# A change to a kernel

A Trainium2 kernel in Tile. Each change is traced through the code before it is run; then its result is given, and at the end why.

## The inputs

From the reference program:

~~~python
D_MODEL = 1024
BATCH = 1
SEQ = 256
DEPTH = 1
MEM_LEN = 256
CONV_W = 512
CONV_WIDTH = 3
ATT_HEADS = 8
ATT_DH = 64
ATT_W = ATT_HEADS * ATT_DH
MOBA_BLOCK = 256
MOBA_TOPK = 3
Q_CHUNK = 16
MEM_HEADS = 4
MEM_DH = 128
MEM_W = MEM_HEADS * MEM_DH
NUM_BUCKETS = 32
MAX_EXACT = NUM_BUCKETS // 2
MAX_DISTANCE = 1024
D_FF = 2816
FFN_CONV_WIDTH = 3
N_BRANCHES = 3
RMS_EPS = 1e-6
NEG = -1e30
IN_SPLITS = [CONV_W, CONV_W, CONV_W, ATT_W, ATT_W, ATT_W, MEM_W, D_MODEL, D_MODEL, D_MODEL]
IN_COLS = sum(IN_SPLITS)
IN_OFFSETS = list(np.cumsum(IN_SPLITS)[:-1])
kernel_name = "hybrid_conv_moba_mem_gated_block"
_drawn_inputs = setup_inputs
def setup_inputs(seed: int = 0) -> dict:
    key = jax.random.key(seed)
    ks = jax.random.split(key, 20)
    def nrm(k, shape, scale):
        return jax.random.normal(k, shape, jnp.float32) * scale
    def gain(k):
        return 1.0 + nrm(k, (DEPTH, D_MODEL), 0.05)
    return {
        "x": nrm(ks[0], (BATCH, SEQ, D_MODEL), 1.0),
        "mem": nrm(ks[1], (BATCH, MEM_LEN, D_MODEL), 1.0),
        "rel_bias": nrm(ks[2], (NUM_BUCKETS, ATT_HEADS), 0.5),
        "g_pre_mix": gain(ks[3]),
        "g_post_mix": gain(ks[4]),
        "g_pre_ffn": gain(ks[5]),
        "g_post_ffn": gain(ks[6]),
        "g_mem": gain(ks[7]),
        "w_in": nrm(ks[8], (DEPTH, D_MODEL, IN_COLS), D_MODEL ** -0.5),
        "b_gate": nrm(ks[9], (DEPTH, N_BRANCHES * D_MODEL), 0.01),
        "conv_mix_w": nrm(ks[10], (DEPTH, CONV_WIDTH, CONV_W), CONV_WIDTH ** -0.5),
        "w_conv_out": nrm(ks[11], (DEPTH, CONV_W, D_MODEL), CONV_W ** -0.5),
        "w_attn_out": nrm(ks[12], (DEPTH, ATT_W, D_MODEL), ATT_W ** -0.5),
        "w_mem_kv": nrm(ks[13], (DEPTH, D_MODEL, 2 * MEM_W), D_MODEL ** -0.5),
        "w_mem_out": nrm(ks[14], (DEPTH, MEM_W, D_MODEL), MEM_W ** -0.5),
        "w_out": nrm(ks[15], (DEPTH, D_MODEL, D_MODEL), D_MODEL ** -0.5),
        "w_up": nrm(ks[16], (DEPTH, D_MODEL, 2 * D_FF), D_MODEL ** -0.5),
        "ffn_conv_w": nrm(ks[17], (DEPTH, FFN_CONV_WIDTH, 2 * D_FF), FFN_CONV_WIDTH ** -0.5),
        "ffn_conv_b": nrm(ks[18], (DEPTH, 2 * D_FF), 0.01),
        "w_down": nrm(ks[19], (DEPTH, D_FF, D_MODEL), D_FF ** -0.5),
    }
def setup_inputs(seed=0):
    import zlib
    import numpy as np
    out = dict(_drawn_inputs(seed))
    spreads = {}
    factors = {'g_mem': 8.0, 'b_gate': 8.0, 'ffn_conv_b': 6.877, 'rel_bias': 4.922}
    for name, (base, spread) in spreads.items():
        noise = np.random.default_rng([zlib.crc32(name.encode()), seed]).standard_normal(out[name].shape)
        drawn = base * np.exp(spread * noise) if base else spread * noise
        out[name] = __import__('jax').numpy.asarray(drawn.astype(out[name].dtype))
    for name, factor in factors.items():
        out[name] = (out[name] * factor).astype(out[name].dtype)
    return out
~~~

## The kernel

This version passes the check below. Lines that stand in the diff are not repeated here, as marked.

~~~python
import math
from contextlib import ExitStack
import numpy as np
import concourse.bass as bass
import concourse.tile as tile
from concourse import mybir
from concourse._compat import with_exitstack
# ... lines 8 to 13 stand in the diff
PSUM = bass.MemoryType.PSUM
P = 128
D = 1024
S = 256
KT = D // P
NT = S // P
H = 8
DH = 64
HM = 4
CW = 512
DFF = 2816
NFB = DFF // P
NB = 32
# ... lines 27 to 32 stand in the diff
    nf = np.maximum(n, NB // 2).astype(np.float32)
    large = NB // 2 + (np.log(nf / np.float32(NB // 2)) / np.float32(math.log(1024 / (NB // 2)))
                       * np.float32(NB - NB // 2)).astype(np.int32)
    bucket = np.where(n < NB // 2, n, np.minimum(large, NB - 1))
    table = np.zeros((NB + 1, TOEP), np.float32)
    table[bucket, np.arange(TOEP)] = 1.0
    table[:, dist < 0] = 0.0
    table[NB, dist < 0] = NEG
    return table
@with_exitstack
def trunk(ctx, tc, x, mem, rel_bias, g_pre_mix, g_post_mix, g_pre_ffn, g_post_ffn, g_mem, w_in, b_gate,
          conv_mix_w, w_conv_out, w_attn_out, w_mem_kv, w_mem_out, w_out, w_up, ffn_conv_w, ffn_conv_b,
          w_down, buckets, out):
    nc = tc.nc
    const = ctx.enter_context(tc.tile_pool(name="const", bufs=1))
    sb = ctx.enter_context(tc.tile_pool(name="sb", bufs=1))
    wp = ctx.enter_context(tc.tile_pool(name="wp", bufs=1))
    wk = ctx.enter_context(tc.tile_pool(name="wk", bufs=2))
    ps = ctx.enter_context(tc.tile_pool(name="ps", bufs=4, space=PSUM))
    dr = ctx.enter_context(tc.tile_pool(name="dr", bufs=1, space=bass.MemoryType.DRAM))
    def f32(ap):
        return ap.bitcast(F32)
    def bank(name="mm"):
# ... lines 56 to 208 stand in the diff
    nc.vector.tensor_copy(brow, pb[:H, :TOEP])
    bd = dr.tile([H, P, TOEP], F32, name="bd")
    nc.gpsimd.dma_start(bd, brow[:, None, :].broadcast_to([H, P, TOEP]))
# ... lines 212 to 376 stand in the diff
            fs.append(up(c))
        if c == 0:
# ... lines 379 to 402 stand in the diff
          "ffn_conv_b", "w_down")
def kernel(**inputs):
    import concourse.bacc as bacc
    from concourse.bass_utils import run_bass_kernel_spmd
    nc = bacc.Bacc("TRN2", target_bir_lowering=False, num_devices=1)
    arrays, args = {}, []
    for name in _NAMES + ("buckets",):
        if name == "buckets":
            a = rel_bucket_table()
        else:
            a = np.asarray(inputs[name])
            if name not in _FLAT and name != "rel_bias":
                a = a[0]
        a = np.ascontiguousarray(a)
        arrays[f"in_{name}_dram"] = a
        args.append(nc.dram_tensor(f"in_{name}_dram", a.shape, mybir.dt.from_np(a.dtype), kind="ExternalInput").ap())
    out = nc.dram_tensor("out_0_dram", (S, D), F32, kind="ExternalOutput").ap()
    with tile.TileContext(nc) as tc:
        trunk(tc, *args, out)
    r = run_bass_kernel_spmd(nc, [arrays], core_ids=[0])
    return r.results[0]["out_0_dram"].reshape(1, S, D)
~~~

## The check

Each version is built for the chip and then run in the instruction-level simulator with its race detector on. The run must end, and the outputs must be finite and agree with the reference within bounds. A version can fail by a data race, a semaphore race, a deadlock, NaN or inf, wrong values, a read of memory that it has not written, or a refusal by the build. The simulator fills memory that was never written with NaN and refuses most reads of bytes that still belong to an earlier tile. Tile gives a tile its slot at its first write; tiles of one tag take their slots in the order in which the code first writes them, while other ready work may be reordered; a deadlock over slots is found when the kernel is built. The race detector takes semaphore waits and drains, with what follows from them, as order. Queue order serves between TensorE's matmuls and transposes, except in the row-tile case below; on another engine it does not order a compute instruction's write after an earlier compute instruction's read, whatever the distance. It also counts as data races, when nothing orders them, two engines on one PSUM bank and 32-partition quadrant, reads included; two matmuls from different row tiles of one tiling mode into one bank and quadrant; and two Pool instructions in which different Q7 cores both read or both write the same 16 partitions, the cores being counted from each operand's start partition. A wait on an engine's compute instruction covers its earlier compute instructions. Most reads of SBUF or PSUM bytes last written under another tensor's name are refused, padding included.

## Change 1, to the kernel above

~~~diff
--- before.py
+++ after.py
@@ -8,6 +8,7 @@
 from concourse.masks import make_identity
 F32 = mybir.dt.float32
 F32R = mybir.dt.float32r
+BF16 = mybir.dt.bfloat16
 AF = mybir.ActivationFunctionType
 ALU = mybir.AluOpType
 AX = mybir.AxisListType
@@ -27,6 +28,8 @@
 NEG = -1e30
 EPS = 1e-6
 TOEP = 384
+WARM = 14
+YB = 6
 def rel_bucket_table():
     dist = 255 - np.arange(TOEP)
     n = np.maximum(dist, 0)
@@ -56,153 +59,244 @@
         return ps.tile([P, 512], F32, tag="mm", name=name, bufs=4)
     def acc(name):
         return ps.tile([P, D], F32, tag="acc", name=name, bufs=2)
-    xs, mems = [], []
     x_sb = sb.tile([P, NT, D], F32, tag="x", name="x_sb")
     m_sb = sb.tile([P, NT, D], F32, tag="E", name="m_sb")
-    for t in range(NT):
-        nc.sync.dma_start(m_sb[:, t], mem[t * P:(t + 1) * P, :])
-    rows = const.tile([64, P], F32, name="rows")
+    def load_tokens(dst, src, c):
+        nc.sync.dma_start(dst[:, :, c:c + 512], src[:, c:c + 512].rearrange("(t p) c -> p t c", p=P))
+    load_tokens(m_sb, mem, 0)
+    misc = sb.tile([P, 1024], F32, tag="z", name="misc")
+    rows, rows2, bk = misc[:64, :P], misc[:, P:3 * P].rearrange("p (a b) -> p a b", b=P), misc[:NB + 1, 512:512 + TOEP]
     r0 = 0
-    for name, src, n in (("gm", g_mem, 8), ("gp", g_pre_mix, 8), ("gf", g_pre_ffn, 8), ("bg", b_gate, 24),
-                         ("cw", conv_mix_w, 12)):
+    for src, n in ((g_mem, 8), (g_pre_mix, 8), (g_pre_ffn, 8), (b_gate, 24), (conv_mix_w, 12)):
         nc.scalar.dma_start(rows[r0:r0 + n, :], src.rearrange("a (n p) -> (a n) p", p=P))
         r0 += n
-    for t in range(NT):
-        nc.scalar.dma_start(x_sb[:, t], x[t * P:(t + 1) * P, :])
-    rows2 = const.tile([P, 2, P], F32, name="rows2")
     nc.gpsimd.dma_start(rows2[:88, 0], ffn_conv_w[0:2, :].rearrange("a (n p) -> (a n) p", p=P))
     nc.gpsimd.dma_start(rows2[:44, 1], ffn_conv_w[2:3, :].rearrange("a (n p) -> (a n) p", p=P))
     nc.gpsimd.dma_start(rows2[44:88, 1], ffn_conv_b.rearrange("a (n p) -> (a n) p", p=P))
     rb = const.tile([NB + 1, H], F32, name="rb")
+    warm = wk.tile([P, 512], BF16, tag="junk", name="warm", bufs=1)
+    ident = const.tile([P, P], F32, name="ident")
+    ones = const.tile([P, P], F32, name="ones")
+    mhalf = const.tile([P, 1], F32, name="mhalf")
+    nc.vector.memset(warm, 0.0)
+    nc.vector.memset(ones, 1.0)
+    nc.vector.memset(mhalf, -0.5)
     nc.vector.memset(rb, 1.0)
+    make_identity(nc, ident)
     nc.gpsimd.dma_start(rb[:NB], rel_bias)
-    bk = const.tile([NB + 1, TOEP], F32, name="bk")
     nc.gpsimd.dma_start(bk, buckets)
-    ident = const.tile([P, P], F32, name="ident")
-    make_identity(nc, ident)
-    mhalf = const.tile([P, 1], F32, name="mhalf")
-    nc.vector.memset(mhalf, -0.5)
-    def load(view, shape):
-        raw = wp.tile([P, 2048], F32, tag="raw", name="raw", bufs=4)
-        v = raw[:, :shape[0] * shape[1]].rearrange("p (a b) -> p a b", b=shape[1])
-        nc.sync.dma_start(v, view)
-        return v
-    def split(v, kt, n):
-        hi = wp.tile([P, 1024], F32R, tag="wh", name="wh", bufs=5).rearrange("p (a b) -> p a b", b=n)
-        lo = wp.tile([P, 1024], F32R, tag="wl", name="wl", bufs=5).rearrange("p (a b) -> p a b", b=n)
-        nc.scalar.activation(hi, v, AF.Copy)
-        nc.vector.tensor_tensor(lo, v, f32(hi), ALU.subtract)
-        return hi, lo
-    def cols(w, c0, n, kt=KT):
-        per = min(2048 // kt, n)
-        for c in range(c0, c0 + n, per):
-            v = load(w[:, c:c + per].rearrange("(k p) c -> p k c", p=P), (kt, per))
-            for b in range(0, per, 1024 // kt):
-                hi, lo = split(v[:, :, b:b + 1024 // kt], kt, 1024 // kt)
-                for j in range(0, 1024 // kt, P):
-                    yield hi[:, :, j:j + P], lo[:, :, j:j + P]
-    def ktiles(w, c0, n):
+    NCH = DFF // 256
+    grans, pieces = [], []
+    def plan_cols(w, c0, n):
         kt = w.shape[0] // P
-        per = 2048 // n
-        for k in range(0, kt, per):
-            v = load(w[k * P:(k + per) * P, c0:c0 + n].rearrange("(k p) c -> p k c", p=P), (per, n))
-            for b in range(0, per, 1024 // n):
-                hi, lo = split(v[:, b:b + 1024 // n], 1024 // n, n)
-                for j in range(1024 // n):
-                    yield hi[:, j], lo[:, j]
-    def mm_cols(dst, wh, wl, ah, al, kt=KT):
+        step = 1024 // kt
+        for c in range(c0, c0 + n, 256):
+            m = min(256, n)
+            grans.append((w[:, c:c + m].rearrange("(k p) c -> p k c", p=P), kt, m))
+            for b in range(0, m, step):
+                pieces.append((len(grans) - 1, slice(0, kt), slice(b, b + step)))
+    def plan_ktiles(w, c0, n, per=None):
+        per = per or 2048 // n
+        step = 1024 // n
+        for k in range(0, w.shape[0] // P, per):
+            grans.append((w[k * P:(k + per) * P, c0:c0 + n].rearrange("(k p) c -> p k c", p=P), per, n))
+            for b in range(0, per, step):
+                pieces.append((len(grans) - 1, slice(b, b + step), slice(0, n)))
+    plan_ktiles(w_mem_kv, 512, 512, 2)
+    plan_cols(w_mem_kv, 0, 512)
+    plan_ktiles(w_in, 2560, 512)
+    for c0 in (1536, 2048, 3072, 512, 1024, 0):
+        plan_cols(w_in, c0, 512)
+    merges = ["g00 y00 g01 g02 y01", "g10 y10 g11 y11 g12 y02 y12"]
+    merges += [f"g{q}0 y{q}0 g{q}1 y{q}1 g{q}2 y{q}2" for q in (2, 3)]
+    merges = [(m[0], int(m[1]), int(m[2])) for m in " ".join(merges).split()]
+    for what, q, n in merges:
+        if what == "g":
+            plan_cols(w_in, 3584 + n * D + q * 256, 256)
+        else:
+            plan_cols((w_conv_out, w_attn_out, w_mem_out)[n], q * 256, 256)
+    plan_ktiles(w_out, 0, D)
+    downs = []
+    for c in range(NCH + 1):
+        if c < NCH:
+            plan_cols(w_up, DFF + c * 256, 256)
+            plan_cols(w_up, c * 256, 256)
+        if c:
+            plan_ktiles(w_down[(c - 1) * 256:c * 256], 0, D)
+    RAWS, PARTS, AHEAD = 3, 5, 3
+    raws, parts = [], []
+    used, freed = 0, 0
+    def load_until(n):
+        while len(raws) < min(n, len(grans)):
+            view, a, b = grans[len(raws)]
+            raw = wp.tile([P, 2048], F32, tag="raw", name="raw", bufs=RAWS)
+            v = raw[:, :a * b].rearrange("p (a b) -> p a b", b=b)
+            nc.sync.dma_start(v, view)
+            raws.append(v)
+    def split_until(n):
+        while len(parts) < min(n, len(pieces), freed + PARTS):
+            g, ra, rb_ = pieces[len(parts)]
+            load_until(g + RAWS)
+            v = raws[g][:, ra, rb_]
+            n_ = v.shape[2]
+            hi = wp.tile([P, 1024], F32R, tag="wh", name="wh", bufs=PARTS).rearrange("p (a b) -> p a b", b=n_)
+            lo = wp.tile([P, 1024], F32R, tag="wl", name="wl", bufs=PARTS).rearrange("p (a b) -> p a b", b=n_)
+            nc.scalar.activation(hi, v, AF.Copy)
+            nc.vector.tensor_tensor(lo, v, f32(hi), ALU.subtract)
+            parts.append((hi, lo))
+    def weights(hold=False):
+        nonlocal used, freed
+        if not hold:
+            freed = used
+        split_until(used + 1 + AHEAD)
+        used += 1
+        return parts[used - 1]
+    def mm_cols(dst, wh, wl, ah, al):
+        kt = wh.shape[1]
         for k in range(kt):
             nc.tensor.matmul(dst, wh[:, k], ah[:, k], start=(k == 0), stop=False)
             nc.tensor.matmul(dst, wh[:, k], al[:, k], start=False, stop=False)
             nc.tensor.matmul(dst, wl[:, k], ah[:, k], start=False, stop=(k == kt - 1))
     def mm_ktile(dsts, wh, wl, ah, al, first, last):
-        n = len(dsts)
-        for i, d in enumerate(dsts):
-            nc.tensor.matmul(d, ah, wh[:, i * 512:(i + 1) * 512], start=first, stop=False)
-        for i, d in enumerate(dsts):
-            nc.tensor.matmul(d, ah, wl[:, i * 512:(i + 1) * 512], start=False, stop=False)
-        for i, d in enumerate(dsts):
-            nc.tensor.matmul(d, al, wh[:, i * 512:(i + 1) * 512], start=False, stop=last)
+        for a, w in ((ah, wh), (ah, wl), (al, wh)):
+            for d, c in dsts:
+                nc.tensor.matmul(d, a, w[:, c:c + 512], start=(first and w is wh and a is ah),
+                                 stop=(last and a is al))
+    def mm3(dst, a, b, first=True, last=True):
+        for n, (i, j) in enumerate(((0, 0), (0, 1), (1, 0))):
+            nc.tensor.matmul(dst, a[i], b[j], start=(first and n == 0), stop=(last and n == 2))
     def hilo(hi, lo, src, scale=1.0):
         nc.scalar.activation(hi, src, AF.Copy, scale=scale)
         if isinstance(scale, float) and scale == 1.0:
             nc.vector.tensor_tensor(lo, src, f32(hi), ALU.subtract)
         else:
             nc.vector.scalar_tensor_tensor(lo, src, scale, f32(hi), op0=ALU.mult, op1=ALU.subtract)
-    def rstd_of(src, name):
-        junk = wk.tile([P, D], F32, tag="pT", name="junk")
-        ss = wk.tile([P, 1], F32, tag="ss", name="ss", bufs=4)
-        nc.scalar.activation(junk, src, AF.Square, accum_out=ss)
-        ms = wk.tile([P, 1], F32, tag="ms", name="ms", bufs=4)
-        nc.vector.tensor_scalar(ms, ss, 1.0 / D, EPS, op0=ALU.mult, op1=ALU.add)
-        r = wk.tile([P, 1], F32, tag="r", name=name, bufs=4)
+    def small(name, n=1):
+        return wk.tile([P, n], F32, tag=f"small{n}", name=name, bufs=8)
+    def square(src, ss):
+        junk = wk.tile([P, 512], F32, tag="junk", name="junk", bufs=1)
+        nc.scalar.activation(junk[:, :src.shape[-1]], src, AF.Square, scale=D ** -0.5, accum_out=ss)
+    def rstd_of(parts_, name):
+        ms = small("ms")
+        if len(parts_) == 2:
+            nc.vector.tensor_scalar(ms, parts_[0], parts_[1], EPS, op0=ALU.add, op1=ALU.add)
+        else:
+            nc.vector.tensor_scalar(ms, parts_[0], EPS, None, op0=ALU.add)
+        r = small(name)
         nc.gpsimd.tensor_tensor(r, ms, mhalf, op=ALU.pow)
         return r
+    def rstd_full(src, name):
+        ss = small("ss", 2)
+        for i in range(2):
+            square(src[:, i * 512:(i + 1) * 512], ss[:, i:i + 1])
+        return rstd_of([ss[:, 0:1], ss[:, 1:2]], name)
+    def spread(rs, name):
+        dg = wk.tile([P, NT, P], F32, tag="dg", name="dg", bufs=1)
+        for t in range(NT):
+            nc.vector.tensor_scalar_mul(dg[:, t], ident, rs[t])
+        p = bank("sp")
+        for t in range(NT):
+            nc.tensor.matmul(p[:, t * P:(t + 1) * P], ones, dg[:, t], start=True, stop=True)
+        r = const.tile([P, S], F32, name=name)
+        nc.vector.tensor_copy(r, p[:, :S])
+        return r
+    def two(p):
+        return p.rearrange("p (b s) -> p b s", s=S)
+    def twice(r):
+        return r[:, None, :].broadcast_to([P, 2, S])
+    def tok(t):
+        return slice(t * P, (t + 1) * P)
+    def transpose_pair(dst, src, g, k):
+        p = bank("tp")
+        for kk in range(2):
+            for t in range(NT):
+                nc.tensor.transpose(p[:, kk * S + t * P:kk * S + (t + 1) * P],
+                                    src[:, t, (k + kk) * P:(k + kk + 1) * P], ident)
+        for kk in range(2):
+            hilo(dst[:, 0, k + kk], dst[:, 1, k + kk], p[:, kk * S:(kk + 1) * S], g[:, k + kk:k + kk + 1])
+    def blocks(nb, a, evac):
+        p, wh, wl = None, None, None
+        for b in range(nb):
+            if wh is None:
+                wh, wl = weights()
+                at = 0
+            if b % 2 == 0:
+                p = bank("ft")
+            mm_cols(p[:, (b % 2) * S:(b % 2 + 1) * S], wh[:, :, at:at + P], wl[:, :, at:at + P], a[:, 0], a[:, 1])
+            at += P
+            if at == wh.shape[2]:
+                wh = None
+            if b % 2:
+                evac(b - 1, p)
+            yield
+    def run(gen):
+        for _ in gen:
+            pass
+    def to_parts(dst, scale=1.0):
+        return lambda b, p: hilo(dst[:, 0, b:b + 2], dst[:, 1, b:b + 2], two(p), scale)
+    load_until(1)
+    load_tokens(m_sb, mem, 512)
+    load_until(2)
+    pw = bank("pw")
+    for _ in range(WARM):
+        nc.tensor.matmul(pw, warm[:, :P], warm, start=True, stop=True)
+    par = const.tile([P, 60], F32, name="par")
     pt = bank("pt")
     nc.tensor.transpose(pt[:, :60], rows[:60, :], ident[:60, :60])
-    par = const.tile([P, 60], F32, name="par")
     nc.vector.tensor_copy(par, pt[:, :60])
     gm, gp, gf, bg, cw = par[:, 0:8], par[:, 8:16], par[:, 16:24], par[:, 24:48], par[:, 48:60]
     bgh = const.tile([P, 24], F32, name="bgh")
+    memT = sb.tile([P, 2, KT, S], F32R, tag="A", name="memT")
+    mv = sb.tile([P, 2, NT, CW], F32R, tag="E", name="mv")
+    pv = acc("pmv")
+    for k in range(0, KT, 2):
+        transpose_pair(memT, m_sb, gm, k)
+        wh, wl = weights()
+        for j in range(2):
+            for t in range(NT):
+                mm_ktile([(pv[:, t * 512:(t + 1) * 512], 0)], wh[:, j], wl[:, j], memT[:, 0, k + j, tok(t)],
+                         memT[:, 1, k + j, tok(t)], k + j == 0, k + j == KT - 1)
+        if k == 2:
+            load_tokens(x_sb, x, 0)
+            load_tokens(x_sb, x, 512)
+    rm = [rstd_full(m_sb[:, t], "rm") for t in range(NT)]
     nc.vector.tensor_scalar_mul(bgh, bg, 0.5)
-    fw = const.tile([P, 2, 4 * NFB], F32, name="fw")
-    for i in range(2):
-        pt = bank("pt")
-        nc.tensor.transpose(pt[:, :88], rows2[:88, i], ident[:88, :88])
-        nc.vector.tensor_copy(fw[:, i], pt[:, :88])
-    def transposed(src, g, tag, name):
-        dst = sb.tile([P, 2, KT, S], F32R, tag=tag, name=name)
-        for k in range(0, KT, 2):
-            p = bank("tp")
-            for kk in range(2):
-                for t in range(NT):
-                    nc.tensor.transpose(p[:, kk * S + t * P:kk * S + (t + 1) * P],
-                                        src[t][:, (k + kk) * P:(k + kk + 1) * P], ident)
-            for kk in range(2):
-                hilo(dst[:, 0, k + kk], dst[:, 1, k + kk], p[:, kk * S:(kk + 1) * S], g[:, k + kk:k + kk + 1])
-        return dst[:, 0], dst[:, 1]
-    def normed(dst, src, name):
-        for t in range(NT):
-            nc.vector.tensor_scalar_mul(dst[:, t], src[:, t], rstd_of(src[:, t], f"{name}{t}"))
-        return [dst[:, t] for t in range(NT)]
-    mh, ml = transposed(normed(m_sb, m_sb, "rm"), gm, "A", "memT")
-    mv = sb.tile([P, 2, NT, CW], F32R, tag="E", name="mv")
-    pv = [bank("pmv0"), bank("pmv1")]
-    for k, (wh, wl) in enumerate(ktiles(w_mem_kv, 512, 512)):
-        for t in range(NT):
-            mm_ktile([pv[t]], wh, wl, mh[:, k, t * P:(t + 1) * P], ml[:, k, t * P:(t + 1) * P], k == 0, k == KT - 1)
     for t in range(NT):
-        hilo(mv[:, 0, t], mv[:, 1, t], pv[t])
-    def features(w, c0, nb, ah, al, kt, evac):
-        p = None
-        for b, (wh, wl) in enumerate(cols(w, c0, nb * P, kt)):
-            if b % 2 == 0:
-                p = bank("ft")
-            mm_cols(p[:, (b % 2) * S:(b % 2 + 1) * S], wh, wl, ah, al, kt)
-            if b % 2:
-                evac(b - 1, p)
-    def to_parts(dst, scale=1.0):
-        def evac(b, p):
-            hilo(dst[:, 0, b:b + 2], dst[:, 1, b:b + 2], p.rearrange("p (b s) -> p b s", s=S), scale)
-        return evac
+        hilo(mv[:, 0, t], mv[:, 1, t], pv[:, t * 512:(t + 1) * 512], rm[t])
+    rms = spread(rm, "rms")
     mk = sb.tile([P, 2, HM, S], F32R, tag="mk", name="mk")
-    features(w_mem_kv, 0, 4, mh, ml, KT, to_parts(mk))
+    def mk_evac(b, p):
+        y = wk.tile([P, 2, S], F32, tag="y", name="y", bufs=YB)
+        nc.vector.tensor_tensor(y, two(p), twice(rms), ALU.mult)
+        hilo(mk[:, 0, b:b + 2], mk[:, 1, b:b + 2], y)
+    gen = blocks(4, memT, mk_evac)
+    next(gen)
     xn = sb.tile([P, NT, D], F32, tag="G", name="xn")
-    hh, hl = transposed(normed(xn, x_sb, "rx"), gp, "B", "hT")
+    for t in range(NT):
+        nc.vector.tensor_scalar_mul(xn[:, t], x_sb[:, t], rstd_full(x_sb[:, t], "rx"))
+    next(gen)
+    hT = sb.tile([P, 2, KT, S], F32R, tag="B", name="hT")
+    for k in range(0, KT, 4):
+        for kk in range(k, k + 4, 2):
+            transpose_pair(hT, xn, gp, kk)
+        next(gen, None)
+    run(gen)
     vp = sb.tile([P, 2, NT, H, P], F32R, tag="A", name="vp")
     nc.gpsimd.memset(f32(vp), 0.0)
-    pv = [bank("pv0"), bank("pv1")]
-    for k, (wh, wl) in enumerate(ktiles(w_in, 2560, 512)):
-        for t in range(NT):
-            mm_ktile([pv[t]], wh, wl, hh[:, k, t * P:(t + 1) * P], hl[:, k, t * P:(t + 1) * P], k == 0, k == KT - 1)
+    pv = acc("pv")
+    for k in range(0, KT, 2):
+        wh, wl = weights()
+        for j in range(2):
+            for t in range(NT):
+                mm_ktile([(pv[:, t * 512:(t + 1) * 512], 0)], wh[:, j], wl[:, j], hT[:, 0, k + j, tok(t)],
+                         hT[:, 1, k + j, tok(t)], k + j == 0, k + j == KT - 1)
     for t in range(NT):
         for j in range(2):
-            src = pv[t].rearrange("p (h j d) -> p h j d", j=2, d=DH)[:, :, j]
+            src = pv[:, t * 512:(t + 1) * 512].rearrange("p (h j d) -> p h j d", j=2, d=DH)[:, :, j]
             hilo(vp[:, 0, t, j::2, j * DH:(j + 1) * DH], vp[:, 1, t, j::2, j * DH:(j + 1) * DH], src)
     qk = sb.tile([P, 2, 2, 4, S], F32R, tag="C", name="qk")
     qT, kT = qk[:, 0], qk[:, 1]
-    features(w_in, 1536, 4, hh, hl, KT, to_parts(qT, DH ** -0.5))
-    features(w_in, 2048, 4, hh, hl, KT, to_parts(kT))
+    run(blocks(4, hT, to_parts(qT, DH ** -0.5)))
     pb = bank("pb")
     nc.tensor.matmul(pb[:H, :TOEP], rb, bk, start=True, stop=True)
     brow = wk.tile([H, TOEP], F32, tag="e", name="brow", bufs=3)
@@ -212,165 +306,198 @@
     bias = sb.tile([P, H, S], F32, tag="bias", name="bias")
     nc.gpsimd.dma_start(bias, bass.AP(tensor=bd.tensor, offset=bd.offset + 127,
                                       ap=[[TOEP - 1, P], [P * TOEP, H], [1, S]]))
+    run(blocks(4, hT, to_parts(kT)))
+    fw = const.tile([P, 2, 4 * NFB], F32, name="fw")
+    for i in range(2):
+        pt = bank("pt")
+        nc.tensor.transpose(pt[:, :88], rows2[:88, i], ident[:88, :88])
+        nc.vector.tensor_copy(fw[:, i], pt[:, :88])
+    qm = sb.tile([P, 2, HM, S], F32R, tag="qm", name="qm")
     oT = sb.tile([P, 2, 4, S], F32R, tag="G", name="oT")
-    def softmax_rows(e, src, n, mx, scale):
-        neg = wk.tile([P, 1], F32, tag="neg", name="neg", bufs=4)
+    omT = sb.tile([P, 2, HM, S], F32R, tag="bias", name="omT")
+    pos = [None]
+    def softmax_tail(e, segs, mx, src, scale):
+        neg = small("neg", 2)
         nc.vector.tensor_scalar_mul(neg, mx, -scale)
-        sm = wk.tile([P, 1], F32, tag="sm", name="sm", bufs=4)
-        nc.scalar.activation(e, src, AF.Exp, bias=neg, scale=scale, accum_out=sm)
-        rc = wk.tile([P, 1], F32, tag="rc", name="rc", bufs=4)
+        sm = small("sm", 2)
+        for i, c in enumerate(segs):
+            nc.scalar.activation(e[:, c], src[:, c], AF.Exp, bias=neg[:, i:i + 1], scale=scale, accum_out=sm[:, i:i + 1])
+        rc = small("rc", 2)
         nc.vector.reciprocal(rc, sm)
-        nc.vector.tensor_scalar_mul(e, e, rc)
-    def attend(pair):
-        po = bank("po")
-        for j in range(2):
-            h = 2 * pair + j
-            r = slice(j * DH, (j + 1) * DH)
-            sc = bank("sc")
-            for i, (c0, n) in enumerate(((0, P), (P, S))):
-                qs = [qT[r, a, pair, i * P:(i + 1) * P] for a in range(2)]
-                ks = [kT[r, a, pair, :n] for a in range(2)]
-                nc.tensor.matmul(sc[:, c0:c0 + n], qs[0], ks[0], start=True, stop=False)
-                nc.tensor.matmul(sc[:, c0:c0 + n], qs[0], ks[1], start=False, stop=False)
-                nc.tensor.matmul(sc[:, c0:c0 + n], qs[1], ks[0], start=False, stop=True)
-            e = wk.tile([P, TOEP], F32, tag="e", name="e", bufs=3)
-            for i, (c0, n) in enumerate(((0, P), (P, S))):
-                mx = wk.tile([P, 1], F32, tag="mx", name="mx", bufs=4)
-                es = e[:, c0:c0 + n]
-                nc.vector.tensor_tensor_reduce(es, sc[:, c0:c0 + n], bias[:, h, S - n:], 1.0, -3e38, ALU.add, ALU.max, mx)
-                softmax_rows(es, es, n, mx, 1.0)
-            pp = bank("pp")
-            for i, (src, dst) in enumerate(((0, 0), (P, P), (2 * P, 2 * P))):
-                nc.tensor.transpose(pp[:, dst:dst + P], e[:, src:src + P], ident)
-            pT = wk.tile([P, 2, TOEP], F32R, tag="pT", name="pT", bufs=2)
-            hilo(pT[:, 0], pT[:, 1], pp[:, :TOEP])
-            vh = [[vp[:, a, t, h, :] for t in range(NT)] for a in range(2)]
-            for n, (a, b) in enumerate(((0, 0), (0, 1), (1, 0))):
-                nc.tensor.matmul(po[:, :S], vh[a][0], pT[:, b, :S], start=(j == 0 and n == 0), stop=False)
-            for n, (a, b) in enumerate(((0, 0), (0, 1), (1, 0))):
-                nc.tensor.matmul(po[:, P:S], vh[a][1], pT[:, b, S:], start=False, stop=(j == 1 and n == 2))
-        hilo(oT[:, 0, pair], oT[:, 1, pair], po[:, :S])
-    for pair in range(4):
-        attend(pair)
-    qm = sb.tile([P, 2, HM, S], F32R, tag="qm", name="qm")
-    features(w_in, 3072, 4, hh, hl, KT, to_parts(qm))
-    omT = sb.tile([P, 2, HM, S], F32R, tag="bias", name="omT")
+        for i, c in enumerate(segs):
+            nc.vector.tensor_scalar_mul(e[:, c], e[:, c], rc[:, i:i + 1])
+    def attend(h):
+        pair, r = h // 2, slice((h % 2) * DH, (h % 2 + 1) * DH)
+        A = acc("at")
+        sc, pp = A[:, :512], A[:, 512:]
+        segs = (slice(0, P), slice(P, TOEP))
+        for i, c in enumerate(segs):
+            mm3(sc[:, c], qT[r, :, pair, tok(i)].rearrange("p a s -> a p s"), kT[r, :, pair, :(i + 1) * P].rearrange(
+                "p a s -> a p s"))
+        e = wk.tile([P, 512], F32, tag="e", name="e", bufs=3)
+        mx = small("mx", 2)
+        for i, c in enumerate(segs):
+            nc.vector.tensor_tensor_reduce(e[:, c], sc[:, c], bias[:, h, (1 - i) * P:], 1.0, -3e38, ALU.add, ALU.max,
+                                           mx[:, i:i + 1])
+        softmax_tail(e, segs, mx, e, 1.0)
+        yield
+        for c in range(0, TOEP, P):
+            nc.tensor.transpose(pp[:, c:c + P], e[:, c:c + P], ident)
+        pT = wk.tile([P, 2, 512], F32R, tag="pT", name="pT", bufs=2)
+        hilo(pT[:, 0, :TOEP], pT[:, 1, :TOEP], pp[:, :TOEP])
+        yield
+        if h % 2 == 0:
+            pos[0] = bank("po")
+        po = pos[0]
+        mm3(po[:, :S], [vp[:, a, 0, h] for a in range(2)], [pT[:, b, :S] for b in range(2)], h % 2 == 0, False)
+        mm3(po[:, P:S], [vp[:, a, 1, h] for a in range(2)], [pT[:, b, S:TOEP] for b in range(2)], False, h % 2 == 1)
+        if h % 2:
+            hilo(oT[:, 0, pair], oT[:, 1, pair], po[:, :S])
+        yield
     def attend_mem(h):
-        sc = bank("scm")
-        for i in range(NT):
-            for n, (a, b) in enumerate(((0, 0), (0, 1), (1, 0))):
-                nc.tensor.matmul(sc[:, i * S:(i + 1) * S], qm[:, a, h, i * P:(i + 1) * P], mk[:, b, h, :],
-                                 start=(n == 0), stop=(n == 2))
-        mx = wk.tile([P, 2], F32, tag="mxm", name="mxm", bufs=2)
-        nc.vector.tensor_reduce(mx, sc.rearrange("p (i s) -> p i s", s=S), axis=AX.X, op=ALU.max)
-        e = wk.tile([P, 512], F32, tag="e", name="em", bufs=3)
-        for i in range(NT):
-            softmax_rows(e[:, i * S:(i + 1) * S], sc[:, i * S:(i + 1) * S], S, mx[:, i:i + 1], P ** -0.5)
-        pp = bank("ppm")
+        A = acc("at")
+        sc, pp = A[:, :512], A[:, 512:]
+        segs = (slice(0, S), slice(S, 2 * S))
+        for i, c in enumerate(segs):
+            mm3(sc[:, c], [qm[:, a, h, tok(i)] for a in range(2)], [mk[:, b, h] for b in range(2)])
+        mx = small("mx", 2)
+        nc.vector.tensor_reduce(mx, two(sc), axis=AX.X, op=ALU.max)
+        e = wk.tile([P, 512], F32, tag="e", name="e", bufs=3)
+        softmax_tail(e, segs, mx, sc, P ** -0.5)
+        yield
         for m in range(NT):
             for i in range(NT):
-                nc.tensor.transpose(pp[:, m * S + i * P:m * S + (i + 1) * P],
-                                    e[:, i * S + m * P:i * S + (m + 1) * P], ident)
-        pT = wk.tile([P, 2, 512], F32R, tag="pT", name="pTm", bufs=2)
+                nc.tensor.transpose(pp[:, m * S + i * P:m * S + (i + 1) * P], e[:, i * S + m * P:i * S + (m + 1) * P],
+                                    ident)
+        pT = wk.tile([P, 2, 512], F32R, tag="pT", name="pT", bufs=2)
         hilo(pT[:, 0], pT[:, 1], pp)
-        po = bank("pom")
+        yield
+        po = bank("po")
         for m in range(NT):
-            for n, (a, b) in enumerate(((0, 0), (0, 1), (1, 0))):
-                nc.tensor.matmul(po[:, :S], mv[:, a, m, h * P:(h + 1) * P], pT[:, b, m * S:(m + 1) * S],
-                                 start=(m == 0 and n == 0), stop=(m == NT - 1 and n == 2))
+            mm3(po[:, :S], [mv[:, a, m, h * P:(h + 1) * P] for a in range(2)],
+                [pT[:, b, m * S:(m + 1) * S] for b in range(2)], m == 0, m == NT - 1)
         hilo(omT[:, 0, h], omT[:, 1, h], po[:, :S])
-    for h in range(HM):
-        attend_mem(h)
+        yield
     z = sb.tile([P, 4, S], F32, tag="z", name="z")
-    features(w_in, 512, 4, hh, hl, KT,
-             lambda b, p: nc.scalar.activation(z[:, b:b + 2], p.rearrange("p (b s) -> p b s", s=S), AF.Copy))
-    features(w_in, 1024, 4, hh, hl, KT,
-             lambda b, p: nc.vector.tensor_tensor(z[:, b:b + 2], p.rearrange("p (b s) -> p b s", s=S), z[:, b:b + 2],
-                                                  ALU.mult))
     cT = sb.tile([P, 2, 4, S], F32R, tag="cT", name="cT")
     def conv_tail(t, src, w0, w1):
         nc.vector.scalar_tensor_tensor(t[:, 1:], src[:, :S - 1], w1, t[:, 1:], op0=ALU.mult, op1=ALU.add)
         nc.vector.scalar_tensor_tensor(t[:, 2:], src[:, :S - 2], w0, t[:, 2:], op0=ALU.mult, op1=ALU.add)
     def conv_evac(b, p):
-        y = wk.tile([P, 2, S], F32, tag="y", name="y", bufs=4)
+        y = wk.tile([P, 2, S], F32, tag="y", name="y", bufs=YB)
         for i in range(2):
             nc.scalar.activation(y[:, i], z[:, b + i], AF.Copy, scale=cw[:, 8 + b + i:9 + b + i])
             conv_tail(y[:, i], z[:, b + i], cw[:, b + i:b + i + 1], cw[:, 4 + b + i:5 + b + i])
-        nc.vector.tensor_tensor(y, p.rearrange("p (b s) -> p b s", s=S), y, ALU.mult)
+        nc.vector.tensor_tensor(y, two(p), y, ALU.mult)
         hilo(cT[:, 0, b:b + 2], cT[:, 1, b:b + 2], y)
-    features(w_in, 0, 4, hh, hl, KT, conv_evac)
-    mg = sb.tile([P, 2, KT, S], F32R, tag="C", name="mg")
-    branches = ((w_conv_out, cT), (w_attn_out, oT), (w_mem_out, omT))
-    def merge(q):
-        total = None
-        for n, (w, yT) in enumerate(branches):
-            sg = wk.tile([P, 2 * S], F32, tag="y", name="sg", bufs=4)
-            def gate_evac(b, p):
-                for i in range(2):
-                    c = 8 * n + 2 * q + i
-                    nc.scalar.activation(sg[:, i * S:(i + 1) * S], p[:, i * S:(i + 1) * S], AF.Tanh, scale=0.5,
-                                         bias=bgh[:, c:c + 1])
-            def out_evac(b, p):
-                nc.vector.scalar_tensor_tensor(sg, sg, 1.0, p, op0=ALU.add, op1=ALU.mult)
-            features(w_in, 3584 + n * D + q * S, 2, hh, hl, KT, gate_evac)
-            features(w, q * S, 2, yT[:, 0], yT[:, 1], 4, out_evac)
-            if total is None:
-                total = sg
-            else:
+    merged = {}
+    def gate(q, n):
+        sg = wk.tile([P, 2 * S], F32, tag="y", name="sg", bufs=YB)
+        merged[q, n] = sg
+        def evac(b, p):
+            for i in range(2):
+                c = 8 * n + 2 * q + i
+                nc.scalar.activation(sg[:, i * S:(i + 1) * S], p[:, i * S:(i + 1) * S], AF.Tanh, scale=0.5,
+                                     bias=bgh[:, c:c + 1])
+        return blocks(2, hT, evac)
+    def branch(q, n):
+        def evac(b, p):
+            sg, total = merged[q, n], merged[q, 0]
+            nc.vector.scalar_tensor_tensor(sg, sg, 1.0, p, op0=ALU.add, op1=ALU.mult)
+            if n:
                 nc.vector.tensor_tensor(total, total, sg, ALU.add)
-        hilo(mg[:, 0, 2 * q:2 * q + 2], mg[:, 1, 2 * q:2 * q + 2], total.rearrange("p (b s) -> p b s", s=S), 0.5)
-    for q in range(4):
-        merge(q)
+            if n == 2:
+                mg = merged["mg"]
+                hilo(mg[:, 0, 2 * q:2 * q + 2], mg[:, 1, 2 * q:2 * q + 2], two(total), 0.5)
+        return blocks(2, (cT, oT, omT)[n], evac)
+    def fill():
+        yield from blocks(4, hT, to_parts(qm))
+        yield from blocks(4, hT, lambda b, p: nc.scalar.activation(z[:, b:b + 2], two(p), AF.Copy))
+        yield from blocks(4, hT, lambda b, p: nc.vector.tensor_tensor(z[:, b:b + 2], two(p), z[:, b:b + 2], ALU.mult))
+        yield from blocks(4, hT, conv_evac)
+        merged["mg"] = sb.tile([P, 2, KT, S], F32R, tag="C", name="mg")
+        for what, q, n in merges:
+            yield from (gate if what == "g" else branch)(q, n)
+    filler = fill()
+    heads = [attend(h) for h in range(H)] + [attend_mem(h) for h in range(HM)]
+    next(heads[0])
+    for i, it in enumerate(heads):
+        next(filler)
+        next(filler)
+        next(it)
+        if i + 1 < len(heads):
+            next(heads[i + 1])
+        next(filler)
+        next(it)
+    run(filler)
+    mg = merged["mg"]
     gains = sb.tile([P, 2, D], F32, tag="cT", name="gains")
     nc.scalar.dma_start(gains[:, 0], g_post_mix.broadcast_to([P, D]))
     nc.scalar.dma_start(gains[:, 1], g_post_ffn.broadcast_to([P, D]))
-    def halves(p):
-        return [p[:, :512], p[:, 512:]]
-    def tok(t):
-        return slice(t * P, (t + 1) * P)
+    HALVES = ((0, slice(0, 512)), (1, slice(512, D)))
+    def post_norm(p, res, gain, dst, name, wait=None):
+        ss = small("ss", 2)
+        y = wk.tile([P, D], F32, tag="pT", name="yo", bufs=2)
+        for i, c in HALVES:
+            square(p[:, c], ss[:, i:i + 1])
+            nc.vector.tensor_tensor(y[:, c], p[:, c], gain[:, c], ALU.mult)
+        r = rstd_of([ss[:, 0:1], ss[:, 1:2]], name)
+        for i, c in HALVES:
+            nc.vector.scalar_tensor_tensor(dst[:, c], y[:, c], r, res[:, c], op0=ALU.mult, op1=ALU.add)
+            if wait:
+                wait(i, c)
     po = [acc("po0"), acc("po1")]
     held = []
-    for k, (wh, wl) in enumerate(ktiles(w_out, 0, D)):
-        if k < 4:
+    def down_tile(p, a, ktiles_, n, by_half=False):
+        for cs in ((0,), (512,)) if by_half else ((0, 512),):
+            for k, ah, al, wh, wl in ktiles_:
+                mm_ktile([(p[:, c:c + 512], c) for c in cs], wh, wl, ah, al, k == 0, k == n - 1)
+    def parts_of(a, k, j, t, w):
+        return (k, a[:, 0, j, tok(t)], a[:, 1, j, tok(t)], w[0][:, 0], w[1][:, 0])
+    for k in range(KT):
+        w = weights(hold=k > KT - 4)
+        if k < KT - 4:
             for t in range(NT):
-                mm_ktile(halves(po[t]), wh, wl, mg[:, 0, k, tok(t)], mg[:, 1, k, tok(t)], k == 0, False)
+                down_tile(po[t], mg, [parts_of(mg, k, k, t, w)], KT)
         else:
-            mm_ktile(halves(po[0]), wh, wl, mg[:, 0, k, tok(0)], mg[:, 1, k, tok(0)], False, k == KT - 1)
-            held.append((k, wh, wl))
-    for k, wh, wl in held:
-        mm_ktile(halves(po[1]), wh, wl, mg[:, 0, k, tok(1)], mg[:, 1, k, tok(1)], False, k == KT - 1)
+            held.append((k, w))
+            if k < KT - 2:
+                down_tile(po[0], mg, [parts_of(mg, k, k, 0, w)], KT)
+    down_tile(po[0], mg, [parts_of(mg, k, k, 0, w) for k, w in held[2:]], KT, True)
     x1 = sb.tile([P, NT, D], F32, tag="qm", name="x1")
-    h2n = sb.tile([P, NT, D], F32, tag="G", name="h2n")
-    for t in range(NT):
-        r = rstd_of(po[t], "ro")
-        nc.vector.scalar_tensor_tensor(x1[:, t], po[t], r, gains[:, 0], op0=ALU.mult, op1=ALU.mult)
-        nc.vector.tensor_tensor(x1[:, t], x1[:, t], x_sb[:, t], ALU.add)
-        r = rstd_of(x1[:, t], "r2")
-        nc.vector.tensor_scalar_mul(h2n[:, t], x1[:, t], r)
-    h2h, h2l = transposed([h2n[:, t] for t in range(NT)], gf, "B", "h2T")
+    post_norm(po[0], x_sb[:, 0], gains[:, 0], x1[:, 0], "ro")
+    r2 = [rstd_full(x1[:, 0], "r2")]
+    down_tile(po[1], mg, [parts_of(mg, k, k, 1, w) for k, w in held[:2]], KT)
+    down_tile(po[1], mg, [parts_of(mg, k, k, 1, w) for k, w in held[2:]], KT, True)
+    h2T = sb.tile([P, 2, KT, S], F32R, tag="B", name="h2T")
+    post_norm(po[1], x_sb[:, 1], gains[:, 0], x1[:, 1], "ro")
+    for k in range(0, KT, 2):
+        transpose_pair(h2T, x1, gf, k)
+    r2.append(rstd_full(x1[:, 1], "r2"))
+    r2s = spread(r2, "r2s")
     pf = [acc("pf0"), acc("pf1")]
-    NCH = DFF // 256
     def up(c):
         res = []
-        for half in range(2):
-            u = wk.tile([P, 2 * S], F32, tag="y", name="u", bufs=4)
+        for half in (1, 0):
+            u = wk.tile([P, 2 * S], F32, tag="y", name="u", bufs=YB)
             res.append(u)
             def evac(b, p):
+                v = wk.tile([P, 2, S], F32, tag="y", name="v", bufs=YB)
+                nc.vector.tensor_tensor(v, two(p), twice(r2s), ALU.mult)
                 for i in range(2):
                     fb = half * NFB + 2 * c + i
                     w0, w1 = fw[:, 0, fb:fb + 1], fw[:, 0, 2 * NFB + fb:2 * NFB + fb + 1]
                     w2, bb = fw[:, 1, fb:fb + 1], fw[:, 1, 2 * NFB + fb:2 * NFB + fb + 1]
-                    src, d = p[:, i * S:(i + 1) * S], u[:, i * S:(i + 1) * S]
-                    nc.scalar.activation(d, src, AF.Identity, bias=bb, scale=w2)
-                    conv_tail(d, src, w0, w1)
-            features(w_up, half * DFF + c * 256, 2, h2h, h2l, KT, evac)
-        a, g = res
+                    d = u[:, i * S:(i + 1) * S]
+                    nc.scalar.activation(d, v[:, i], AF.Identity, bias=bb, scale=w2)
+                    conv_tail(d, v[:, i], w0, w1)
+            run(blocks(2, h2T, evac))
+        g, a = res
         nc.scalar.activation(a, a, AF.Gelu_apprx_tanh)
         nc.vector.tensor_tensor(a, a, g, ALU.mult)
         f = sb.tile([P, 2, 2, S], F32R, tag=("mk", "z", "bias")[c % 3], name="f")
-        hilo(f[:, 0], f[:, 1], a.rearrange("p (b s) -> p b s", s=S))
+        hilo(f[:, 0], f[:, 1], two(a))
         return f
-    downs = ktiles(w_down, 0, D)
     fs, held = [], []
     for c in range(NCH + 1):
         if c < NCH:
@@ -379,24 +506,19 @@
             continue
         f = fs[c - 1]
         for j in range(2):
-            wh, wl = next(downs)
+            w = weights(hold=(c == NCH and j == 1))
             k = 2 * (c - 1) + j
-            for t in range(NT):
-                if t and c > NCH - 1:
-                    held.append((k, j, wh, wl))
-                    continue
-                mm_ktile(halves(pf[t]), wh, wl, f[:, 0, j, tok(t)], f[:, 1, j, tok(t)], k == 0, k == NFB - 1)
-    for k, j, wh, wl in held:
-        f = fs[k // 2]
-        mm_ktile(halves(pf[1]), wh, wl, f[:, 0, j, tok(1)], f[:, 1, j, tok(1)], False, k == NFB - 1)
+            if c < NCH:
+                for t in range(NT):
+                    down_tile(pf[t], f, [parts_of(f, k, j, t, w)], NFB)
+            else:
+                held.append((k, j, w))
+    y_out = sb.tile([P, NT, D], F32, tag="G", name="y_out")
     for t in range(NT):
-        r = rstd_of(pf[t], "rf")
-        y = wk.tile([P, D], F32, tag="pT", name="yo")
-        for i in range(2):
-            c = slice(i * 512, (i + 1) * 512)
-            nc.vector.scalar_tensor_tensor(y[:, c], pf[t][:, c], r, gains[:, 1, c], op0=ALU.mult, op1=ALU.mult)
-            nc.vector.tensor_tensor(y[:, c], y[:, c], x1[:, t, c], ALU.add)
-            nc.sync.dma_start(out[tok(t), c], y[:, c])
+        down_tile(pf[t], f, [parts_of(f, k, j, t, w) for k, j, w in held], NFB, True)
+    for t in range(NT):
+        post_norm(pf[t], x1[:, t], gains[:, 1], y_out[:, t], "rf",
+                  lambda i, c: nc.sync.dma_start(out[tok(t), c], y_out[:, t, c]))
 _FLAT = ("g_pre_mix", "g_post_mix", "g_pre_ffn", "g_post_ffn", "g_mem", "b_gate", "ffn_conv_b")
 _NAMES = ("x", "mem", "rel_bias", "g_pre_mix", "g_post_mix", "g_pre_ffn", "g_post_ffn", "g_mem", "w_in", "b_gate",
           "conv_mix_w", "w_conv_out", "w_attn_out", "w_mem_kv", "w_mem_out", "w_out", "w_up", "ffn_conv_w",
~~~

### Trace

1. Hunks in order.
 - Header: `BF16`, `WARM`, `YB`.
 - Loading: `rows`, `rows2`, `bk` become views of `misc` (tag "z"). `warm` (tag "junk"), `ones` and a BF16 warm-up into an "mm" bank are new.
 - Weights: one plan (`grans`, `pieces`) with `weights()`. "raw" goes from 4 to 3 slots; "wh" and "wl" keep 5.
 - Norms: split sums, `spread`, and scaling by 1/rms after the matmul for mem and for the FFN.
 - Attention: generators on "acc" tiles, interleaved with `fill()`.
 - Tail: `post_norm`, held k-tiles, `y_out` in tag "G".

2. Does the piece order match the consumers?
 - `plan_ktiles(w_mem_kv, 512, 512, 2)` gives four `[2,512]` pieces for four trips of `k`. The four `[8,128]` pieces of `plan_cols(w_mem_kv, 0, 512)` are all drawn before `run(gen)` returns, and the four `w_in` 2560 pieces come next.
 - Then 1536 (q), 2048 (k), 3072 (qm), 512, 1024 and 0 follow, in the order the code runs them.
 - A gate is two `[8,128]` pieces. A branch is one `[4,256]` piece, cut by `at` = 0, 128, with `at == wh.shape[2]` at 256.
 - `up` runs `for half in (1, 0)`, the plan puts `DFF + c * 256` first, and `g, a = res` undoes the swap. The down pieces follow in both. The sequences agree.

3. Can a "wh" slot or a "raw" slot be waited on by its own reader?
 - `freed = used` precedes `split_until(used + 1 + AHEAD)`. The newest part is index used+3, which needs part used-2 released; every index below `used` has had its matmuls issued.
 - For `w_out`, k=4 sets freed=F, and k=5, 6, 7 hold. At k=7 the request F+7 is capped at F+5. Part F+4 needs F-1, which was consumed at k=3. Parts F..F+3 stay live for `po[1]`, and the next unheld call comes after `held` is used.
 - At the end, c=11 holds j=1, so two parts live.
 - Raw: before piece g is split, grans up to g+2 are loaded. Gran g+2 needs g-1, whose splits are already issued.
 No cycle appears.

4. Is `oT` or `omT` read before it is written?
 - The filler takes three steps per head. Steps 1 to 16 are qm, z, z and conv; g00 is 17-18, y00 19-20, g01 21-22, g02 23-24, y01 25-26.
 - Head 7 finishes in iteration 7, after 24 steps, so y01, the first reader of `oT`, starts in iteration 8.
 - Next come g10 27-28, y10 to 30, g11 to 32, y11 to 34, g12 35-36. y02 is 37, in `run(filler)`, after head 11 wrote the last `omT`. It fits exactly.
 - `qm` is complete at step 4; `attend_mem(0)` starts in iteration 7.

5. Reused single slots.
 - C: `mg` is first written in y02, after the last `qk` read.
 - bias: `omT` is first written in head 8's third stage; the last bias read is head 7's first stage.
 - z: `misc` is last read by the `fw` transposes, before `fill()`.
 - E: `mv` is written after both `rm` squares over `m_sb`. A: the `vp` memset follows `run(gen)`.
 - G, qm, B and cT change hands after their last readers.
 - An f tile returns to its tag three chunks later; f of chunk 0 is last read at c=1 and replaced at c=3.

6. Ring depth.
 - At g12 the gate tiles 00, 02, 10, 12 are live, and 01 and 11 are already summed: at most six, and `YB = 6`. g20 follows the y02 release. In `up`, two u and two v make four.
 - "acc" holds head i and head i+1; stage two of i reads `pp` before stage one of i+1 needs more.
 - "mm": `po` spans two heads with at most two "ft" allocations between; four slots suffice. The total is 4 + 2·2 = 8 banks.

7. PSUM hazards.
 - `square(p[:, c], ...)` on ScalarE and `nc.vector.tensor_tensor(y[:, c], p[:, c], ...)` read one bank. Does anything order them? Tile serialises same-bank accesses of two engines within a tensor, so these reads are ordered.
 - Odd heads use rows 64 to 127 for scores, even heads rows 0 to 63. Consecutive heads have different `A` tiles, and a slot returns only after VectorE has read the scores.
 - The Trainium skill says a `first_mm` matmul clears written bits over the bank, not data. In "ft" the first column group is finished when the second starts. In `po`, only the even head's first product starts. By-half down tiles keep each half in its own bank, with start at k=0 only.
 - `mm_ktile` sets start on (ah, wh) alone and stop on the al product.

8. Unwritten reads.
 - `rows[:60]`: 8+8+8+24+12 = 60 rows. `rows2[:88, 1]` is 44+44. `bk` is columns 512 to 895 of 33 rows.
 - `pp[:, :TOEP]` is covered by three transposes, and `pT` is read only up to `TOEP`. `pw` is never read.
 - `junk` shares its slot with `warm` and is only written. All closed by these ranges.

9. Arithmetic.
 - `Square` with scale 1/32 sums to the mean, then EPS is added.
 - `spread`: ones times diag(r) puts r of token n in column n on every partition.
 - `mv` has tokens on partitions, so `rm[t]` is a legal per-partition scale. `mk` and FFN features have tokens on columns, so `twice(...)` is right, and it precedes the token convolution.
 - Bias slice `(1 - i) * P` equals the old `S - n`. In `post_norm`, (p·gain)·r + res is the old formula.

10. Operands. VectorE takes one PSUM input each time; `tensor_scalar` takes a pointer and an immediate; GpSimd touches no PSUM. The bf16 warm-up accumulates in fp32 PSUM, 512 columns.

11. Space, bytes per partition.
 - sb: 110592. wp: 3·8192 + 10·4096 = 65536.
 - wk: 2048 + 12288 + 6144 + 1024 + 8192 + 512 = 30208.
 - const: 32+512+512+32+256+96+704+1024+1024 = 4192.
 - Sum 210528 against about 208 KiB: about 2,300 left. The passing version sums to about 212496, so the new one is smaller.

12. Weighing. No fault was found. The riskiest new access is y01 reading `oT` one step after head 7; the count of `next(filler)` closes it, with the merge string placing y01 at step 25. The remaining doubt is in builder handling of the permuted view `"p a s -> a p s"` and in slot bookkeeping. The forecast is a pass.

Verdict before the run: it passes the check (chance of passing: 85 in 100).

### Result

The version passed the check.

## Why change 1 passed

A near version read memory that it had not written, or went out of bounds:

~~~text
RuntimeError: Attempt to read data for sbuf tensor oT_809 (id: 113) accessed memory that's potentially conflicting with
  - xn_314 (line 270, id: 55)
~~~

From that version to this one:

~~~diff
--- before.py
+++ after.py
@@ -108,8 +108,12 @@
     for c0 in (1536, 2048, 3072, 512, 1024, 0):
         plan_cols(w_in, c0, 512)
-    for q in range(4):
-        for n, w in enumerate((w_conv_out, w_attn_out, w_mem_out)):
+    merges = ["g00 y00 g01 g02 y01", "g10 y10 g11 y11 g12 y02 y12"]
+    merges += [f"g{q}0 y{q}0 g{q}1 y{q}1 g{q}2 y{q}2" for q in (2, 3)]
+    merges = [(m[0], int(m[1]), int(m[2])) for m in " ".join(merges).split()]
+    for what, q, n in merges:
+        if what == "g":
             plan_cols(w_in, 3584 + n * D + q * 256, 256)
-            plan_cols(w, q * 256, 256)
+        else:
+            plan_cols((w_conv_out, w_attn_out, w_mem_out)[n], q * 256, 256)
     plan_ktiles(w_out, 0, D)
     downs = []
@@ -388,23 +392,23 @@
         hilo(cT[:, 0, b:b + 2], cT[:, 1, b:b + 2], y)
     merged = {}
-    def merge(q):
-        total = None
-        for n, yT in enumerate((cT, oT, omT)):
-            sg = wk.tile([P, 2 * S], F32, tag="y", name="sg", bufs=YB)
-            def gate_evac(b, p):
-                for i in range(2):
-                    c = 8 * n + 2 * q + i
-                    nc.scalar.activation(sg[:, i * S:(i + 1) * S], p[:, i * S:(i + 1) * S], AF.Tanh, scale=0.5,
-                                         bias=bgh[:, c:c + 1])
-            def out_evac(b, p):
-                nc.vector.scalar_tensor_tensor(sg, sg, 1.0, p, op0=ALU.add, op1=ALU.mult)
-            yield from blocks(2, hT, gate_evac)
-            yield from blocks(2, yT, out_evac)
-            if total is None:
-                total = sg
-            else:
+    def gate(q, n):
+        sg = wk.tile([P, 2 * S], F32, tag="y", name="sg", bufs=YB)
+        merged[q, n] = sg
+        def evac(b, p):
+            for i in range(2):
+                c = 8 * n + 2 * q + i
+                nc.scalar.activation(sg[:, i * S:(i + 1) * S], p[:, i * S:(i + 1) * S], AF.Tanh, scale=0.5,
+                                     bias=bgh[:, c:c + 1])
+        return blocks(2, hT, evac)
+    def branch(q, n):
+        def evac(b, p):
+            sg, total = merged[q, n], merged[q, 0]
+            nc.vector.scalar_tensor_tensor(sg, sg, 1.0, p, op0=ALU.add, op1=ALU.mult)
+            if n:
                 nc.vector.tensor_tensor(total, total, sg, ALU.add)
-        mg = merged["mg"]
-        hilo(mg[:, 0, 2 * q:2 * q + 2], mg[:, 1, 2 * q:2 * q + 2], two(total), 0.5)
+            if n == 2:
+                mg = merged["mg"]
+                hilo(mg[:, 0, 2 * q:2 * q + 2], mg[:, 1, 2 * q:2 * q + 2], two(total), 0.5)
+        return blocks(2, (cT, oT, omT)[n], evac)
     def fill():
         yield from blocks(4, hT, to_parts(qm))
@@ -413,6 +417,6 @@
         yield from blocks(4, hT, conv_evac)
         merged["mg"] = sb.tile([P, 2, KT, S], F32R, tag="C", name="mg")
-        for q in range(4):
-            yield from merge(q)
+        for what, q, n in merges:
+            yield from (gate if what == "g" else branch)(q, n)
     filler = fill()
     heads = [attend(h) for h in range(H)] + [attend_mem(h) for h in range(HM)]
~~~

The place that the message names is `oT`. It shares tag "G" with `xn`, and its last pair is written only in head 7's third stage.

Each loop trip calls `next(filler)` three times, the third just before the last `next(it)`. So 24 filler steps precede that write. The qm, z, z and conv blocks take steps 1 to 16.

In the near version `merge(q)` ran gate then branch for n = 0, 1, 2: 17-18, 19-20, then the gate of n = 1 at 21-22 and its branch on `oT` at 23-24. Step 23 reads all four k-tiles of `oT`, before pair 3 was written. Those bytes still belonged to `xn`, and the message names `oT_809` against `xn_314`.

The passing line `"g00 y00 g01 g02 y01"` puts `g02` at 23-24, so `y01` starts at 25, in trip 8. The second string puts `y02` at 37; the loop ends at step 36 with head 11's write of `omT`. The near order would have read `omT` at 27-28 as well; it stopped earlier, so that was not run.

The loop that calls `plan_cols` walks the same `merges`, so the weights follow the new order. The deciding rule, that most reads of bytes last written under another tensor's name are refused, comes from the check and the message.

On a chip. No chip run of this version is shown, and a pass in the simulator leaves that open.

The trace in hindsight. The forecast was right. Step 4 decided it: it counts 24 filler steps before head 7's last stage, `y01` at 25, 36 steps before `omT` is complete and `y02` at 37. All four numbers recount, and the near version's message confirms that one slot earlier fails.

Step 11 is 16 bytes short in one number, which it gives as approximate: "The passing version sums to about 212496". With the 32-byte padding used for the new sum it is 212512 (110592 + 73728 + 23488 + 4704). The new total, 210528, and the about 2,300 bytes left are right.

The pass settles, for the build and the simulator, the two doubts left in step 12: the view `"p a s -> a p s"` and the slot bookkeeping. No step rested on a left-out line.

To carry over. When generators interleave producers with a consumer, count the consumer's `next` steps up to each producer's last write, and check that the first read comes later in code order, above all for a tile that takes over another tile's tag.
